# Hybrid layer: input projection, convolution, window and memory attention, output projection

A Trainium2 kernel in Tile, and a series of changes to it. Each change is traced through the code, then its result is given.

The input projection runs in three phases over blocks of 2 × 260 token columns. Phase 0's two plain blocks use eight products each, and all other blocks use the seven products of `PRODUCTS`, whose S and T operands are formed on VectorE by `w_sums`, `first_sums` and `t_sum`. Operands are split into a high and a low part so that TensorE accumulates three products into PSUM. `evict` then combines the banks into the `z` tiles of single-slot pools, and the `finish` jobs consume them one or two steps later through `pending`. Attention from chunk 1 on and the output projection follow in newly opened pools, with `start` and `late_start` interleaving attention units and sample stages with the output blocks. Tile dependences, slot counts, `tc.keep_in_program_order` and `tc.issue_after` order the work.

## The inputs

The reference program's inputs, by name, type and shape:

~~~text
x_prompt: float32 [1, 4096, 1024]
x_sample: float32 [8, 8, 1024]
mem_prompt: float32 [1, 256, 1024]
cache_win_k: float32 [1, 8, 128, 2, 64]
cache_win_v: float32 [1, 8, 128, 2, 64]
state_conv: float32 [1, 8, 2, 256]
cache_mem_k: float32 [1, 8, 256, 4, 64]
cache_mem_v: float32 [1, 8, 256, 4, 64]
norm_pre: float32 [1, 1024]
norm_post: float32 [1, 1024]
norm_mem: float32 [1, 1024]
w_in: float32 [1, 1024, 2816]
conv_w: float32 [1, 3, 256]
attn_sinks: float32 [1, 8]
w_mem_kv: float32 [1, 1024, 512]
w_out: float32 [1, 1024, 1024]
~~~

## The kernel

This version passes the check below. Parts that the changes do not touch are left out, as marked.

~~~python
from contextlib import ExitStack
import concourse.bass as bass
import concourse.tile as tile
from concourse import mybir
from concourse.masks import make_identity
from concourse._compat import with_exitstack
F32 = mybir.dt.float32
F32R = mybir.dt.float32r
U8 = mybir.dt.uint8
AF = mybir.ActivationFunctionType
ALU = mybir.AluOpType
AX = mybir.AxisListType
P = 128
D = 1024
KT = D // P
KH = KT // 2
HD = 64
NS = 64
NB = 8
NT = 4096 + NS
HW = 260
XR = 320
KR = 416
NBLK = NT // (2 * HW)
CT = 256
NCH = 4096 // CT
EPS = 1e-6
SCALE = 0.125
NEG = -3.0e38
PRODUCTS = (("A11", "B11"), ("A12", "B21"), ("S2", "T2"), ("S3", "T3"), ("S1", "T1"), ("S4", "B22"), ("A22", "T4"))
NP_ = len(PRODUCTS)
PHASES = (((8, 9), (14, 15), (16, 17), (12, 13)), ((0, 1), (2, 3), (4, 5), (6, 7)), ((10, 11), (18, 19), (20, 21)))
PLAIN_BLOCKS = 2
def f(ap):
    return ap.bitcast(F32)
@with_exitstack
def hybrid_layer(ctx: ExitStack, tc: tile.TileContext, a: dict):
    nc = tc.nc
    TE, V, S, G, DMA = nc.tensor, nc.vector, nc.scalar, nc.gpsimd, nc.sync
    const = ctx.enter_context(tc.tile_pool(name="const", bufs=1))
    tiny = ctx.enter_context(tc.tile_pool(name="tiny", bufs=3))
    gpre = const.tile([P, KT], F32, name="gpre")
    S.dma_start(gpre, a["gpre"])
    ident = const.tile([P, P], F32, name="ident")
    make_identity(nc, ident)
    mhalf = const.tile([P, 8], F32, name="mhalf")
    G.memset(mhalf, -0.5)
    gmem = const.tile([P, KT], F32, name="gmem")
    convw = const.tile([P, 2, 3], F32, name="convw")
    diag = const.tile([P, 2 * HW], F32, name="mix_s")
# ... lines 51 to 58 left out
    wa = ctx.enter_context(tc.tile_pool(name="wa", bufs=3 * NP_))
    pa = ExitStack()
    wb_stack = ExitStack()
    wb = wb_stack.enter_context(tc.tile_pool(name="wb", bufs=NP_, side="right"))
    psa = ExitStack()
    place = ctx.enter_context(tc.tile_pool(name="place", bufs=1)).tile([P, 2, KH, HW], F32, name="place")
    pads = [0]
    def pad(where, n, side="left"):
        pads[0] += 1
        where.enter_context(tc.tile_pool(name=f"pad{pads[0]}", bufs=1, side=side)).tile([P, n], F32, name=f"pad{pads[0]}")
    hxp = pa.enter_context(tc.tile_pool(name="hx", bufs=4))
    hp = pa.enter_context(tc.tile_pool(name="hp", bufs=2))
# ... lines 71 to 73 left out
    def z_pool(where, name, w=2):
        return where.enter_context(tc.tile_pool(name=name, bufs=1))
    def open_phase(ph):
        nonlocal tp, natp, pa2, pa1, wide
        wide = 0 if ph == 0 else 2
        if ph == 0:
            z = [z_pool(kept_z, f"z{n}") for n in range(4)]
            natp = own.enter_context(tc.tile_pool(name="nat", bufs=2))
# ... lines 82 to 86 left out
        else:
            tp = [own.enter_context(tc.tile_pool(name=f"t2{n}", bufs=3)) for n in "ab"]
            z = [z_pool(own, n) for n in ("z8", "z9", "y0", "y1", "z10", "y2")]
            zp[2], zp[1] = [z[0], z[1], z[4]], [z[2], z[3], z[5]]
        if ph < 2:
            tp = own.enter_context(tc.tile_pool(name=f"t{ph}", bufs=(7, 9)[ph]))
        if ph != 1:
            psa.close()
            bank = lambda name, bufs: psa.enter_context(tc.tile_pool(name=name, bufs=bufs, space=bass.MemoryType.PSUM))
# ... lines 96 to 101 left out
    def accumulator(i, w, name):
        tag = "xy"[i % 2]
        if pa1 is None:
            return pa2[tag].tile([P, 2, 512], F32, tag=tag, name=name)
        return pa1[tag, w].tile([P, w, 512], F32, tag="c", name=name)
    def z_tile(w, name):
        pool = zp[w].pop(0)
        used[w].append(pool)
        return pool.tile([P, w, 2, HW], F32, tag="z", name=name)
    def z_done(order):
        for w in zp:
            zp[w] += [used[w][i] for i in order if i < len(used[w])]
            used[w] = []
    late = []
    def flush():
        for fn in late:
            fn()
        late.clear()
    store_queue = [G]
    def store(dst, src):
        if store_queue[0] is G:
            G.dma_start(dst, src)
        else:
            late.append(lambda: DMA.dma_start(dst, src))
    def temp(name, which=None):
        if isinstance(tp, list):
            third["turn"] = 1 - third.get("turn", 0)
            return tp[third["turn"] if which is None else which].tile([P, 2 * HW], F32, tag="t", name=name)
        return tp.tile([P, wide + 2 * HW], F32, tag="t", name=name)
    def w_slot(qi, name):
        return (wa if qi < 3 else wb).tile([P, 2, 512], F32R, tag="w", name=name)
    def w_raw(pair, o):
        return a["w_in"][pair[int(o[1]) - 1]][:, 512 * (int(o[2]) - 1) : 512 * int(o[2])]
    def w_split(w, raw):
# ... lines 136 to 139 left out
    def w_load(ph, qi, o, queue=DMA):
        pair = PHASES[ph][qi]
        raw = temp(f"wr{ph}_{qi}{o}")[:, :512]
        queue.dma_start(raw, w_raw(pair, o) if o[0] == "A" else sd[pair][o])
        return raw
    def w_sums(pair, step, keep):
        t = sums_of.setdefault(pair, {})
        if step == 0:
            for o in ("A21", "A22", "A11", "A12"):
                t[o] = temp(f"ws{pair[0]}{o}")[:, :512]
                DMA.dma_start(t[o], w_raw(pair, o))
        elif step == 1:
            s1 = temp(f"ws{pair[0]}S1")[:, :512]
            V.tensor_tensor(s1, t["A21"], t["A22"], op=ALU.add)
            V.tensor_tensor(t["A22"], s1, t["A11"], op=ALU.subtract)
            keep("S2", t["A22"])
            V.tensor_tensor(t["A21"], t["A11"], t["A21"], op=ALU.subtract)
            keep("S3", t["A21"])
            keep("S1", s1)
        else:
            V.tensor_tensor(t["A12"], t["A12"], t["A22"], op=ALU.subtract)
            keep("S4", t["A12"])
    sums_of = {}
    def to_dram(pair):
        sd[pair] = {}
        def keep(o, t):
            sd[pair][o] = tc.dram_tile([P, 512], F32, name=f"sd{pair[0]}{o}")
            store(sd[pair][o], t)
        return keep
    def x_tile(ph, b, o):
        kept = () if ph + b == 0 else ("B11", "B21") if (ph, b) == (0, 1) else ("B12", "B22")
        return place[:, kept.index(o)] if o in kept else hxp.tile([P, KH, HW], F32, tag="hx", name=f"x{ph}_{b}{o}")
    def x_load(ph, b, o, parts=KH):
        kh, g0 = int(o[1]) - 1, (2 * b + int(o[2]) - 1) * HW
        t = x_tile(ph, b, o)
# ... lines 175 to 182 left out
    RG = 104
# ... lines 184 to 186 left out
    def rows_load(b, again=False):
        rows[b] = (temp(f"rb{b}")[:, : 2 * HW] if again else natp.tile([P, 2 * HW], F32, tag="rb", name=f"rb{b}"))
        DMA.dma_start(rows[b], rowd[b].partition_broadcast(P))
    def row_load(j):
        if j < 5 * NBLK:
            g = RG * j - NS
            if 2 <= j < 10 or 12 <= j < 14:
                t = (wa if j < 7 or j == 12 else wb).tile([P, 2, 512], F32, tag="w", name=f"nat{j}")
                t = nat[j] = t.rearrange("p a n -> p (a n)")
            else:
                t = nat[j] = natp.tile([P, D], F32, tag="nat", name=f"nat{j}")
# ... lines 198 to 202 left out
    def row_step():
# ... lines 204 to 207 left out
        if i == 0:
            nat["r"] = tiny.tile([P, 8], F32, tag="r", name=f"r{b}", bufs=3)
# ... lines 210 to 230 left out
    def rows_product(b):
        acc = rows[b]
        for half in range(2):
            TE.matmul(acc[:, half], ones[:RG], diag[:RG, HW * half : HW * half + HW], start=True, stop=True)
        rows[b] = natp.tile([P, 2 * HW], F32, tag="rb", name=f"rb{b}")
        S.copy(rows[b].rearrange("p (a n) -> p a n", a=2), acc)
# ... lines 237 to 249 left out
    def gain(x, o):
        for k in range(KH):
            in_turn(S.mul(x[:, k], x[:, k], gain_of(o, k)))
    def in_turn(ins):
        if store_queue[0] is DMA:
            tc.keep_in_program_order(ins)
# ... lines 256 to 260 left out
    def t_sum(ph, b, o):
        ops = xs[ph, b]
        if o in ("T1", "T2"):
            ops[o] = hxp.tile([P, KH, HW], F32, tag="hx", name=f"x{ph}_{b}{o}")
            x, y = ("B12", "B11") if o == "T1" else ("B22", "T1")
        else:
            x, y = ("B22", "B12") if o == "T3" else ("B21", "T2")
            ops[o] = ops["B12"] if o == "T3" else ops["B21"]
        ins = V.tensor_tensor(ops[o], ops[x], ops[y], op=ALU.subtract)
        if ph == 1:
            if store_queue[0] is DMA:
                tc.keep_in_program_order(ins)
            store(hd[b][o], ops[o])
    begins = {"hi": 48, "lo": 16}
    def split_tile(tag, name):
        n = begins[tag]
        return hp.tile([P, KH, XR], F32R, tag=tag, name=name)[:, :, n : n + HW]
    def split(src, name):
        hi, lo = split_tile("hi", f"hi{name}"), split_tile("lo", f"lo{name}")
        S.copy(hi, src)
        V.tensor_tensor(lo, src, f(hi), op=ALU.subtract)
        return hi, lo
    def product(w, h, bank, first=True, last=True):
        i = 0
        for k in range(KH):
            ks = slice(k * P, (k + 1) * P)
            for l, r in ((w[:, 0, ks], h[0][:, k]), (w[:, 0, ks], h[1][:, k]), (w[:, 1, ks], h[0][:, k])):
                TE.matmul(bank[:, :HW], l, r, start=first and i == 0, stop=last and i == 3 * KH - 1)
                i += 1
    def evict(p, banks, z1, z2):
# ... lines 291 to 308 left out
    def flat(z):
        return z.rearrange("p a n -> p (a n)")
# ... lines 311 to 337 left out
    def us_load():
        for ct in range(2):
            us_of.append(tiny.tile([P, NB, 10], F32, tag="us", name=f"us{ct}", bufs=2))
# ... lines 341 to 346 left out
    def finish_conv(b, ct, zc, zh, zg, zb):
# ... lines 348 to 362 left out
        ub_prev[ct] = tiny.tile([P, 2], F32, tag=f"tail{ct}", name=f"tail{b}_{ct}", bufs=2)
# ... lines 364 to 382 left out
    def finish(ph, b, zz, second):
        jobs = []
        for qi, pair in enumerate(PHASES[ph]):
            z, ct = zz[qi // 2][second][:, qi % 2], pair[second]
            if ct < 8:
                if not second and qi % 2:
                    jobs.append(lambda z=z, c=ct // 4: finish_conv_gate(b, c, z))
                elif second and qi % 2:
                    z1, z2 = zz[qi // 2]
                    zq = z1[:, 0], z2[:, 0], z1[:, 1], z2[:, 1]
                    jobs.append(lambda zq=zq, c=ct // 4: finish_conv(b, c, *zq))
            elif ct == 13:
                jobs.append(lambda z=z: finish_v(b, z))
            elif ct in (8, 9, 14, 15, 16, 17):
                idx = ct - 6 if ct < 12 else ct - 10
                jobs.append(lambda z=z, idx=idx: finish_gate(b, z, idx))
            else:
                idx = 0 if ct == 12 else ct - 9 if ct < 12 else ct - 15
                jobs.append(lambda z=z, idx=idx: finish_parts(b, z, idx, second))
        return jobs
# ... lines 403 to 407 left out
    ones = own.enter_context(tc.tile_pool(name="ones", bufs=1)).tile([P, P], F32, name="ones")
    G.memset(ones, 1.0)
    def h_load(i):
        if i < len(steps) and steps[i][0] == 2:
            ph, b, p = steps[i]
            o = PRODUCTS[p][1]
            t = hxp.tile([P, KH, HW], F32, tag="hx", name=f"x{ph}_{b}{o}")
            DMA.dma_start(t, hd[b][o])
            xs.setdefault((ph, b), {})[o] = t
    def h_split(i):
        if i < len(steps):
            ph, b, p = steps[i]
            o = PRODUCTS[p][1]
            hs[i] = split(xs[ph, b][o], f"{ph}_{b}{o}")
    def x_of(ph, b, o, parts=KH):
        if ph == 0 or b < PLAIN_BLOCKS:
            t = x_load(ph, b, o, parts)
        else:
            t = x_tile(ph, b, o)
            DMA.dma_start(t, hd[b][o])
        xs.setdefault((ph, b), {})[o] = t
    def x_gain(ph, b, o):
        if ph == 0 or b < PLAIN_BLOCKS:
            gain(xs[ph, b][o], o)
    def x_scale(ph, b, o):
        if ph == 0 or b < PLAIN_BLOCKS:
            scale(xs[ph, b][o], b, o)
# ... lines 435 to 437 left out
    def next_block(ph, b, p):
        nph, nb = (ph, b + 1) if b + 1 < NBLK else (ph + 1, 0)
        load = lambda o: lambda: x_of(nph, nb, o)
        ready = lambda o: lambda: x_ready(nph, nb, o)
        jobs = []
        if nph < 2:
            jobs += {0: "B11", 3: "B21 B12", 4: "B22"} .get(p, "").split() if ph == 0 else \
                    {0: "B11", 3: "B21", 4: "B12", 5: "B22"}.get(p, "").split()
            jobs = [load(o) for o in jobs]
        if ph == 0:
            jobs.insert(0, row_queue)
            if 1 <= p < 4:
                jobs.append(row_step)
        if p == 1 and nph == 1 and nb < PLAIN_BLOCKS:
            jobs.append(lambda: rows_load(nb, nb > 0))
        if nph < 2:
            jobs += [ready(o) for o in ({4: "B11", 5: "B21 B12", 6: "B22"} if ph == 0 else
                                        {4: "B11", 5: "B21", 6: "B12 B22"}).get(p, "").split()]
        if ph == 0 and 4 <= p < 6:
            jobs.append(row_step)
        if nph < 2:
            if p == 6:
                jobs.append(lambda: t_sum(nph, nb, "T1"))
        return jobs
    PLAIN = (("A21", "B11", "x"), ("A11", "B11", "y"), ("A22", "B21", "x"), ("A12", "B21", "y"),
             ("A21", "B12", "x"), ("A11", "B12", "y"), ("A22", "B22", "x"), ("A12", "B22", "y"))
    raw0, zz, pending, h0, kept = {}, {}, {}, {}, {}
    def x_split(b, o, meanwhile=lambda: None):
        x = xs[0, b][o]
        h0[b, o] = hi, lo = [split_tile(n, f"{n}0_{b}{o}") for n in ("hi", "lo")]
        for k in range(KH):
            if k == 1:
# ... lines 470 to 479 left out
    def first_sums(q, k):
        def again(o):
            t, w = temp(f"wa{q}{o}")[:, :512], ws[0, q, o]
            V.tensor_tensor(t, f(w[:, 0]), f(w[:, 1]), op=ALU.add)
            return t
        if k == 0:
            t21, t22 = again("A21"), again("A22")
            s1 = kept[q, "S1"] = temp(f"wa{q}S1")[:, :512]
            V.tensor_tensor(s1, t21, t22, op=ALU.add)
            t11 = again("A11")
            V.tensor_tensor(t22, s1, t11, op=ALU.subtract)
            V.tensor_tensor(t21, t11, t21, op=ALU.subtract)
            kept[q, "S2"], kept[q, "S3"] = t22, t21
        else:
            t12 = kept[q, "S4"] = again("A12")
            V.tensor_tensor(t12, t12, again("S2") if q == 3 else kept[q, "S2"], op=ALU.subtract)
    def first_fills(q, *os):
        for o in os:
            first_fill(o, q, kept[q, o])
    def z_rows(b, row):
        def one(z):
            z = z.rearrange("p a b n -> p a (b n)")
            V.tensor_tensor(z, z, rows[b].unsqueeze(1).to_broadcast([P, 2, 2 * HW]), op=ALU.mult)
        return [lambda z=zz[b][q][row]: one(z) for q in range(2)]
    def plain_jobs(b, s):
# ... lines 505 to 512 left out
        return {
# ... lines 514 to 519 left out
            (0, 6): lambda: [*parts(1, "B11"), *row, *fills(1, "S1", "S4"), *sums(3, 0), *row],
            (0, 7): lambda: [*row, *fills(3, "S2", "S3"), lambda: rows_diag()],
            (1, 0): lambda: [*parts(1, "B21"), *row, *row, lambda: rows_bank(0), lambda: rows_product(0), *z_rows(0, 1)],
            (1, 1): lambda: [*z_rows(0, 0), *done(0, 1), *row, *row],
            (1, 2): lambda: [*parts(1, "B12"), *done(0, 0), *fills(3, "S1"), *row],
            (1, 3): lambda: sums(2, 0),
            (1, 4): lambda: [*row, lambda: rows_diag(), lambda: rows_bank(2), *parts(1, "B22"), *gains(2, "B11"), *sums(2, 1),
                             *fills(2, "S2")],
            (1, 5): lambda: [lambda: rows_product(2), *fills(2, "S3"), *row, *fills(2, "S1"), *gains(2, "B21"), *fills(2, "S4"),
                             *row],
            (1, 6): lambda: [*scales(2, "B11"), *gains(2, "B12"), *scales(2, "B21", "B12"), *row],
            (1, 7): lambda: [lambda: h_split(0), *gains(2, "B22"), *scales(2, "B22"), lambda: t_sum(0, 2, "T1"), *row,
                             *z_rows(1, 1)],
        }[b, s]()
    def plain_loads(b, s):
        if s + b == 0:
            first_w("A22")
        for j in {(0, 0): (0,), (0, 1): (1,), (0, 2): (2, 3, 4), (0, 3): (5, 6, 7), (0, 4): (8, 9, 10), (0, 5): (11,),
                  (0, 7): (12, 13)}.get((b, s), ()):
            row_load(j)
        if (b, s) == (0, 1):
            first_w("A12")
        for nb, o in {(0, 1): [(0, "B12")], (0, 2): [(0, "B22")], (0, 3): [(1, "B11")], (0, 4): [(1, "B21")],
                      (0, 6): [(1, "B12")], (0, 7): [(1, "B22")], (1, 2): [(2, "B11")], (1, 3): [(2, "B21")],
                      (1, 4): [(2, "B12")], (1, 5): [(2, "B22")]}.get((b, s), ()):
            x_of(0, nb, o)
        row_queue()
    def plain_block(b):
        banks, zz[b] = {}, [[None, None], [None, None]]
        for s, (wo_, ho, tag) in enumerate(PLAIN):
            flush()
            plain_loads(b, s)
            jobs, done, adds = plain_jobs(b, s), 0, s % 4 > 1
            row, half = 1 - s % 2, s // 4
            for q in range(4):
                if q % 2 == 0 and not adds:
                    banks[q // 2, tag] = accumulator("xy".index(tag), 2, f"c0_{b}_{q}_{s}")
                product(ws[0, q, wo_], h0[b, ho], banks[q // 2, tag][:, q % 2], not adds, adds)
                if adds and q % 2:
                    if half == 0:
                        zz[b][q // 2][row] = z_tile(2, f"z0_{b}_{q}_{row}")
                    S.copy(zz[b][q // 2][row][:, :, half], banks[q // 2, tag][:, :, :HW])
                upto = len(jobs) * (q + 1) // 4
                for fn in jobs[done:upto]:
                    fn()
                done = upto
        z_done((0, 1, 2, 3))
# ... lines 567 to 571 left out
    S.mul(tiny.tile([P, 8], F32, tag="mx", name="table"), mhalf, 1.0)
# ... lines 573 to 575 left out
    warm = hp.tile([P, KH, XR], F32R, tag="lo", name="warm").rearrange("p k n -> p (k n)")
    G.memset(f(warm[:, : P + 512]), 1.0)
    for n in (416, 416, 416, 416, 512, 512, 512, 416):
        TE.matmul(idle[:, 0, :n], warm[:, :P], warm[:, P : P + n], start=True, stop=True)
    x_split(0, "B11", lambda: first_fill("A21", 0))
    for q in range(4):
        if q > 0:
            first_fill("A21", q)
        if q > 1:
            first_w("A11", q)
    DMA.dma_start(convw, a["convw"])
    for b in range(PLAIN_BLOCKS):
        plain_block(b)
    ends = finish(0, 1, zz[1], 1)
    pending[0] = [*ends[:2], *z_rows(1, 0), *ends[2:]]
    ends = finish(0, 1, zz[1], 0)
    pending[1], pending[2] = ends[:3], ends[3:]
    pending[3] = [lambda: first_sums(3, 1), lambda: first_fills(3, "S4")]
    right = ctx.enter_context(ExitStack())
    mem_stack = ExitStack()
    mss = const.tile([P, 4], F32, name="mss")
    third = {}
    def third_start():
        keep = right.enter_context(tc.tile_pool(name="memkv", bufs=1, side="right"))
        third["mk"] = keep.tile([P, 2, 4 * 256 + 32], F32R, name="mk")[:, :, : 4 * 256].rearrange("p a (h k) -> p a h k", k=256)
        third["mkv"] = keep.tile([P, 2, 512], F32, name="mkv")
        third["vt"] = keep.tile([P, P], F32, name="vt")
        sink, nsink = (keep.tile([P, 8], F32, name=n) for n in ("sink", "nsink"))
        third["sink"], third["nsink"] = sink, nsink
        wmask = third["wmask"] = keep.tile([P, 2, P], U8, name="wmask")
        negs = third["negs"] = keep.tile([P, 2, P], F32, name="negs")
# ... lines 607 to 611 left out
        third["pre"] = right.enter_context(tc.tile_pool(name="pre", bufs=1, side="right"))
        third["parts"] = third["pre"].tile([P, 12, CT], F32, tag="q", name="mparts").rearrange("p (a b) n -> p a (b n)", a=6)
        third["pre"].tile([P, 16], F32, tag="pad", name="padk")
        third["mrows"] = third["pre"].tile([P, 4, KR], F32, tag="k", name="mrows").rearrange("p a n -> p (a n)")
        third["mem"] = mem_stack.enter_context(tc.tile_pool(name="mem", bufs=3, side="right"))
        tc.keep_in_program_order(DMA.dma_start(gmem, a["gmem"]))
    def mem_load(k):
        xm = third["mem"].tile([P, 256], F32, tag="xm", name=f"xm{k}")
        DMA.dma_start(xm, a["memt"][:, k, :])
        wm = third["mem"].tile([P, 512], F32, tag="wm", name=f"wm{k}")
# ... lines 622 to 634 left out
    def mem_product(k):
        if k == 0:
            third["acc"] = [third["ps"].tile([P, 512], F32, tag="m", name=f"mem_acc{m}") for m in range(2)]
# ... lines 638 to 640 left out
        wh = third["mem"].tile([P, 512], F32R, tag="wh", name=f"wh{k}", bufs=1)
# ... lines 642 to 647 left out
    def mem_sum():
        if "sum" not in third:
            return
        k, xs, wh, wl = third.pop("sum")
        for m in range(2):
            ms = slice(m * P, (m + 1) * P)
            for i, (x, w) in enumerate(((0, wh), (1, wh), (0, wl))):
                tc.keep_in_program_order(TE.matmul(third["acc"][m], xs[:, x, ms], w, start=k + i == 0, stop=k == KT - 1 and i == 2))
# ... lines 656 to 661 left out
    def mem_keys():
        mk, mkv = third["mk"], third["mkv"]
        t = third["ps"].tile([P, 512], F32, tag="m", name="mkt").rearrange("p (j m k) -> p j m k", j=2, m=2)
# ... lines 665 to 674 left out
    def third_jobs(b, p):
        n = NP_ * (b - 1) + p
        jobs = []
        at = {4 * k // 3: k for k in range(KT)}
        if n in at:
            jobs.append(lambda: mem_load(at[n]))
        if n - 2 in at:
            jobs.append(lambda: mem_product(at[n - 2]))
        if n in (0, 3, 6, 9):
            jobs.append(lambda: mem_rows(n // 3))
        if n in (2, 5, 8, 11):
            jobs.append(lambda: mem_row_sums((n - 2) // 3))
        if n == 12:
            jobs.append(mem_rms)
        if n == 13:
            jobs.append(mem_out)
        if n == 14:
            jobs.append(mem_keys)
        if n == 15:
            jobs.append(first_chunk)
        if n > 15 and third["chunk"]:
            jobs.append(third["chunk"].pop(0))
        elif n > 15 and len(chunks) == 1:
            jobs.append(lambda: chunk_load(1))
        return jobs
    def first_chunk():
        mem_stack.close()
        third["work"] = mem_stack.enter_context(tc.tile_pool(name="work", bufs=5, side="right"))
# ... lines 703 to 711 left out
    raws = {}
    def next_load(nph, q, o, dst=None):
        if dst is None:
            raws[q, o] = w_load(nph, q, o)
        else:
            raws[q, o] = dst
            DMA.dma_start(dst, w_raw(PHASES[nph][q], o) if o[0] == "A" else sd[PHASES[nph][q]][o])
    def next_fill(nph, q, o):
        ws[nph, q, o] = w_slot(q, f"w{nph}_{q}{o}")
        w_split(ws[nph, q, o], raws.pop((q, o)))
    def next_loads(o, rows_place=False):
        jobs = []
        for h in range(2):
            def pair(h=h):
                t = natp.tile([P, D], F32, tag="nat", name=f"wn{h}{o}") if rows_place else None
# ... lines 727 to 733 left out
    def wo_load(j):
        h, k = divmod(j, KT)
        if 10 <= j < 14:
            if j % 2 == 0:
                third["raw"] = hxp.tile([P, KH, HW], F32, tag="hx", name=f"wor{j}").rearrange("p k n -> p (k n)")
            wo_raw[j] = third["raw"][:, 512 * (j % 2) : 512 * (j % 2) + 512]
        else:
            wo_raw[j] = third["work"].tile([P, 512], F32, tag="u", name=f"wor{j}")
        DMA.dma_start(wo_raw[j], a["w_out"][k][:, 512 * h : 512 * h + 512])
    def wo_split(j):
        h, k = divmod(j, KT)
        wo[k][h] = wa.tile([P, 2, 512], F32R, tag="w", name=f"wo{k}_{h}")
        w_split(wo[k][h], wo_raw.pop(j))
    last = NBLK - 1
    SWITCH = {(0, last - 1, 6): lambda: next_loads("A11", True),
# ... lines 749 to 753 left out
              (1, 0, 3): lambda: [*next_fills("S1"), *next_loads("A22")],
              (1, 0, 4): lambda: next_fills("S4"),
              (1, 0, 5): lambda: next_fills("A22")}
    def gains_load():
        third["gpost"] = wa.tile([P, 2, 512], F32, tag="w", name="gpost").rearrange("p a n -> p (a n)")
        DMA.dma_start(third["gpost"], a["gpost"].partition_broadcast(P))
    def input_projection():
        for i, (ph, b, p) in enumerate(steps):
            if ph > 0 and b == 0 and p == 0:
                h_split(i + 1)
                for fn in pending.pop(i, ()):
                    fn()
                flush()
                in_order.close()
                store_queue[0] = DMA
                own.close()
                if ph == 2:
                    kept_z.close()
                    wb_stack.close()
                open_phase(ph)
                if ph == 2:
                    third_start()
            quads = range(len(PHASES[ph]))
            flush()
            h_load(i + 3)
            if ph == 0 or b > 0 or p > 0:
                h_split(i + 1)
            jobs = list(pending.pop(i, ()))
            if ph < 2 and p < 3:
                jobs.insert(0, lambda: t_sum(ph, b, f"T{p + 2}"))
            if ph < 2:
                jobs += next_block(ph, b, p)
            if (ph, b, p) == (0, last, 2):
                jobs.append(us_load)
            if ph == 2:
                jobs += third_jobs(b, p)
            if (ph, b) in sums_at and p in (2, 3, 4):
                jobs.append(lambda pair=sums_at[ph, b], k=p - 2: w_sums(pair, k, sums_to[pair]))
            if i > 0 and steps[i - 1][0] == 1 and steps[i - 1][1] == NBLK - 1:
                o = PRODUCTS[steps[i - 1][2]][0]
                for q in range(len(PHASES[2])):
                    load, fill = lambda q=q, o=o: next_load(2, q, o), lambda q=q, o=o: next_fill(2, q, o)
                    if o in ("S4", "A22"):
                        pending.setdefault(i + 1, []).append(load)
                        pending.setdefault(i + 3, []).append(fill)
                    else:
                        jobs.append(load)
                        pending.setdefault(i + 1, []).append(fill)
            if ph == 2 and b == last:
                for j in ((0, 1, 2), (3, 4), (5, 6, 7), (8, 9, 10, 11), (12, 13, 14, 15), (), ())[p]:
                    jobs.append(lambda j=j: wo_load(j))
                    pending.setdefault(i + (3 if j in (10, 11) else 2), []).append(lambda j=j: wo_split(j))
                if p == 1:
                    pending.setdefault(i + 1, []).append(gains_load)
                if p == 4:
                    jobs.append(blocks[0].split)
# ... lines 810 to 814 left out
            for q in quads:
                w = min(2, len(quads) - q // 2 * 2)
                if q % 2 == 0:
                    if p < 2:
                        zz[b][q // 2][1 - p] = z_tile(w, f"z{ph}_{b}_{q}_{1 - p}")
                    acc = accumulator(i, w, f"c{ph}_{b}_{q}_{p}")
                product(ws[ph, q, PRODUCTS[p][0]], hs[i], acc[:, q % 2])
                if q % 2 == w - 1:
                    evict(p, acc, *zz[b][q // 2])
                upto = len(jobs) * (q + 1) // len(quads)
                for fn in jobs[done:upto]:
                    fn()
                done = upto
            mem_sum()
            if p == NP_ - 1:
                z_done((0, 2, 1, 3) if ph == 1 else (2, 3, 0, 1) if ph == 0 else (1, 0))
            if p >= 5:
                ends = finish(ph, b, zz[b], p - 5)
                now = 2 if ph == 0 and b < NBLK - 1 else 1 if ph == 1 and b == 0 else len(ends)
                pending.setdefault(i + 1, []).extend(ends[:now])
                pending.setdefault(i + 2, []).extend(ends[now:])
        for i in sorted(pending):
            for fn in pending[i]:
                fn()
        flush()
    chunks = {}
    def open_attention():
        nonlocal ps, mixp, places, vp, bp, bq, yp
        own.close()
        mem_stack.close()
        psa.close()
        pa.close()
        ps = {tag: ctx.enter_context(tc.tile_pool(name=f"ps{tag}", bufs=1 if tag == "pv" else 2, space=bass.MemoryType.PSUM))
              for tag in ("s", "t", "z", "pv")}
        vp = ctx.enter_context(tc.tile_pool(name="vp", bufs=5, side="right"))
        yp = ctx.enter_context(tc.tile_pool(name="yp", bufs=2, side="right"))
        bq = att.enter_context(tc.tile_pool(name="bq", bufs=1))
        places = {tag: att.enter_context(tc.tile_pool(name=tag, bufs=1 if tag == "yn" else 2))
                  for tag in ("sm", "p", "yn", "pt", "pv")}
        pad(att, 16)
        keys = att.enter_context(tc.tile_pool(name="keys", bufs=1))
        places["xpt"] = att.enter_context(tc.tile_pool(name="xpt", bufs=2))
        bp = {"k": keys, "vT": att.enter_context(tc.tile_pool(name="vT", bufs=1)), "q": bq}
        mixp = att.enter_context(tc.tile_pool(name="mixp", bufs=1))
        late = att.enter_context(tc.tile_pool(name="late", bufs=1))
        third["neg"] = late.tile([P, 4, 192], F32, name="sneg")
        third["scol"] = late.tile([P, 2], F32, name="scol")
        third["zs"] = late.tile([P, 14, NS], F32, name="zs")
        DMA.dma_start(third["neg"], a["smask"])
        DMA.dma_start(third["scol"][:, 0:1], a["sinkcol"])
    ps = mixp = places = vp = bp = bq = yp = None
    att = ctx.enter_context(ExitStack())
    def psum(tag, name):
        if ps is None:
            return third["ps"].tile([P, 512], F32, tag="m", name=name)
        if tag == "pv":
            return ps[tag].tile([P, 2, 512], F32, tag=tag, name=name)[:, 0]
        return ps[tag].tile([P, 512], F32, tag=tag, name=name)
    def work(shape, tag, name):
        if ps is None:
            return third["work"].tile(shape, F32, tag="u", name=name)
        return places[tag].tile(shape, F32, tag=tag, name=name)
    class Pipe:
        def __init__(self):
            self.waiting, self.due, self.t = [], {}, 0
        def add(self, pair):
            left, right, both = pair
            self.waiting += [(left, None), (right, both)]
        def start(self):
            values, transposes, factors = self.due.pop(self.t, ([], [], []))
            at = lambda n: self.due.setdefault(self.t + n, ([], [], []))
            if self.waiting:
                unit, both = self.waiting.pop(0)
                next(unit)
                at(1)[2].append(unit)
                at(2)[1].append(unit)
                if both is not None:
                    at(3)[0].append(both)
            for fn in values:
                fn()
            for unit in (*transposes, *factors):
                next(unit, None)
            self.t += 1
        def drain(self):
            while self.waiting or self.due:
                self.start()
    def both_values(o, left, right):
        n = len(left)
        for i in range(n):
# ... lines 904 to 907 left out
    class Chunk:
# ... lines 909 to 914 left out
        def load_keys(self):
            c, t0 = self.c, self.t0
            self.kst = self.pool("k").tile([P, 4, KR], F32R, tag="k", name=f"kst{c}")[:, :, : P + CT]
# ... lines 918 to 924 left out
            self.vT = self.pool("vT").tile([P, CT], F32, tag="vT", name=f"vT{c}")
            DMA.dma_start(self.vT, vd[:, self.ts])
        def load_queries(self):
            self.q = self.pool("q").tile([P, 12, CT], F32R, tag="q", name=f"q{self.c}")
            for part in range(2):
                for hh in range(2):
                    half = hh if part == 0 else 1 - hh
                    G.dma_start(self.q[half * 64 : half * 64 + 64, hh::2, :],
                                  qd[part, 1:7, hh * 64 : hh * 64 + 64, self.ts].rearrange("j p n -> p j n"))
        def load_mix(self):
            if self.c % 3 == 0:
                self.mix = place.rearrange("p a k n -> p (a k n)")[:, : KT * CT].rearrange("p (k n) -> p k n", k=KT)
            else:
                self.mix = (yp if self.c % 3 == 2 else mixp).tile([P, KT, CT], F32, tag="mix", name=f"mix{self.c}", bufs=1)
            DMA.dma_start(self.mix, md[:, :, self.ts].rearrange("k p n -> p k n"))
        def values(self, vt_prev):
            c = self.c
            self.vts = [vt_prev]
            for i in range(2):
                if c == 0:
                    vt = third["vt"] if i else third["work"].tile([P, P], F32, tag="v", name="vt0_0", bufs=1)
                else:
                    vt = vp.tile([P, P], F32, tag="v", name=f"vt{c}_{i}")
                self.vts.append(vt)
                if c == 0:
                    self.value(i, psum("t", f"vtp{c}_{i}")[:, 0:P])
# ... lines 951 to 959 left out
        def cross_pair(self, j, band_values):
            c, pts = self.c, [[], []]
            def both():
                banks = ps["pv"].tile([P, 2, 512], F32, tag="pv", name=f"wo{c}_{j}") if c else None
# ... lines 964 to 971 left out
        def cross_unit(self, h, pts):
# ... lines 973 to 975 left out
            mx, nm, den, rd = (tiny.tile([P, 4], F32, tag=n, name=f"x{n}{c}_{h}") for n in ("mx", "nm", "den", "rd"))
# ... lines 977 to 1022 left out
        def window_unit(self, i, kvh, steps):
# ... lines 1024 to 1035 left out
            mx = tiny.tile([P, 4], F32, tag="mx", name=f"wmx{b}_{kvh}")
            V.tensor_reduce(mx, sm, axis=AX.X, op=ALU.max)
            nm = tiny.tile([P, 4], F32, tag="nm", name=f"wnm{b}_{kvh}")
            V.scalar_tensor_tensor(nm, mx, -SCALE, third["nsink"][:, 4 * kvh : 4 * kvh + 4], op0=ALU.mult, op1=ALU.min)
            es = tiny.tile([P, 4], F32, tag="es", name=f"wes{b}_{kvh}")
            V.tensor_tensor(es, nm, third["sink"][:, 4 * kvh : 4 * kvh + 4], op=ALU.add)
            S.activation(es, es, AF.Exp)
            den = tiny.tile([P, 4], F32, tag="den", name=f"wden{b}_{kvh}")
# ... lines 1044 to 1047 left out
            rd = tiny.tile([P, 4], F32, tag="rd", name=f"wrd{b}_{kvh}")
# ... lines 1049 to 1089 left out
    def sample_mem(bh):
        zs, nb = third["zs"], NB // 2
        big = (bq, third["pre"])[bh].tile([P, 12, CT], F32, tag="q", name=f"sq{bh}")
        km, (p, on, pt) = big[:, 0:8].rearrange("p (a b) n -> p a b n", a=2), (big[:, i] for i in (8, 9, 10))
        qb = big[:, 11].rearrange("p (j b c) -> p j b c", j=2, b=nb)
        vm = (mixp, yp)[bh].tile([P, KT, CT], F32, tag="mix", name=f"svm{bh}", bufs=1).rearrange("p (a b) n -> p a b n", a=2)
# ... lines 1096 to 1111 left out
        mx, nm, den, rd = (tiny.tile([P, 4], F32, tag=n, name=f"sm{n}{bh}") for n in ("mx", "nm", "den", "rd"))
# ... lines 1113 to 1141 left out
    def sample_window():
        zs = third["zs"]
        keys = bp["k"].tile([P, 4, KR], F32, tag="k", name="skc").rearrange("p a n -> p (a n)")[:, : 4 * (P + CT)]
# ... lines 1145 to 1148 left out
        msk = bp["vT"].tile([P, 4 * CT], U8, tag="vT", name="smask")[:, : 4 * 192].rearrange("p (a n) -> p a n", a=4)
# ... lines 1150 to 1159 left out
        values = third["pre"].tile([P, 4, KR], F32, tag="k", name="svc").rearrange("p a n -> p (a n)")[:, : 4 * (P + CT)]
        vc = values[:, : NB * P].rearrange("p (b k) -> p b k", b=NB)
        DMA.dma_start(vc, a["cwv"])
        vn = vp.tile([P, P], F32, tag="v", name="svn")[:64]
# ... lines 1164 to 1183 left out
        mx = tiny.tile([P, 4], F32, tag="mx", name="swmx")
# ... lines 1185 to 1187 left out
        nm = tiny.tile([P, 4], F32, tag="nm", name="swnm")
        V.tensor_scalar(nm, mx, -SCALE, scol[:, 1:2], op0=ALU.mult, op1=ALU.min)
        es = tiny.tile([P, 4], F32, tag="es", name="swes")
        S.activation(es, nm, AF.Exp, bias=scol[:, 0:1])
        den = tiny.tile([P, 4], F32, tag="den", name="swden")
# ... lines 1193 to 1195 left out
        rd = tiny.tile([P, 4], F32, tag="rd", name="swrd")
# ... lines 1197 to 1218 left out
        tc.keep_in_program_order(DMA.dma_start(a["o_kn"], zs[:, 4:6, :]))
        tc.keep_in_program_order(DMA.dma_start(a["o_kc"], a["cwk_nat"]))
        tc.keep_in_program_order(DMA.dma_start(a["o_vc"], a["cwv_nat"]))
        yield
    class Block:
        def __init__(self, b):
            self.b, self.m = b, NS if b == 32 else P
        def load(self):
            b, m = self.b, self.m
            self.xr = yp.tile([P, D], F32, tag="xr", name=f"xr{b}")
            DMA.dma_start(self.xr[:m], a["x_s"] if b == 32 else a["x_p"][b * P : (b + 1) * P, :])
        def split(self):
            parts = lambda n: wa.tile([P, 2, 512], F32R, tag="w", name=n).rearrange("p a (b n) -> p (a b) n", n=P)
            b = self.b
            if b == 32:
                hi = mixp.tile([P, KT, CT], F32R, tag="mix", name="mh_s", bufs=1)[:, :, :P]
                S.copy(hi[:, :, 0:NS], mix_s)
                V.tensor_tensor(hi[:, :, NS:P], mix_s, f(hi[:, :, 0:NS]), op=ALU.subtract)
                self.hl = [hi]
                return
            src = chunks[b // 2].mix[:, :, (b % 2) * P : (b % 2) * P + P]
            hi, lo = parts(f"mh{b}"), parts(f"ml{b}")
            S.copy(hi, src)
            V.tensor_tensor(lo, src, f(hi), op=ALU.subtract)
            self.hl = [hi, lo]
        def run(self, last, start, split, starts):
            b, m = self.b, self.m
            yn = work([P, D], "yn", f"yn{b}")
            dst = a["o_ys"] if b == 32 else a["o_yp"][b * P : (b + 1) * P, :]
            st = tiny.tile([P, 4], F32, tag="ms", name=f"yst{b}")
            parts = [(0, 512), (512, 768), (768, D)] if last else [(0, 512), (512, D)]
            for p, (c0, c1) in enumerate(parts):
                if p == 1:
                    split()
                acc = psum("z", f"y{b}_{p}")[:, : c1 - c0]
                j, passes = 0, 3 if m == P else 2
                for k in range(KT):
                    if k in starts:
                        start()
                    for l, r in ((0, 0), (1, 0), (0, 1)) if m == P else ((0, 0), (0, 1)):
                        TE.matmul(acc, self.hl[l][:, k], wo[k][c0 // 512][:, r, c0 % 512 : c0 % 512 + c1 - c0], start=j == 0, stop=j == passes * KT - 1)
                        j += 1
                if m < P:
                    S.copy(yn[:m, c0:c1], acc[m : 2 * m])
                    V.tensor_tensor(acc[:m], acc[:m], yn[:m, c0:c1], op=ALU.add)
                end = last and p == 2
                if not end:
                    V.tensor_tensor(yn[:m, c0:c1], acc[:m], gpost[:m, c0:c1], op=ALU.mult)
                S.activation((psum("t", "sq") if end else acc)[:m, : c1 - c0], acc[:m], AF.Square, scale=float(D) ** -0.5, accum_out=st[:m, p : p + 1])
                if last and p == 1:
                    V.tensor_tensor(st[:m, 0:1], st[:m, 0:1], st[:m, 1:2], op=ALU.add)
            p = len(parts) - 1
            V.tensor_scalar(st[:m, 3:4], st[:m, 0:1], st[:m, p : p + 1], EPS, op0=ALU.add, op1=ALU.add)
            G.tensor_tensor(st[:m, 3:4], st[:m, 3:4], mhalf[:m, 0:1], op=ALU.pow)
            if last:
                V.tensor_tensor(yn[:m, 768:D], acc[:m], gpost[:m, 768:D], op=ALU.mult)
            for cs in (slice(0, 512), slice(512, D)) if last else (slice(0, D),):
                V.scalar_tensor_tensor(self.xr[:m, cs], yn[:m, cs], st[:m, 3:4], self.xr[:m, cs], op0=ALU.mult, op1=ALU.add)
                DMA.dma_start(dst[:, cs], self.xr[:m, cs])
    blocks = [Block(b) for b in (*range(31), 32, 31)]
    input_projection()
    open_attention()
    chunks[1].load_mix()
    blocks[0].load()
    blocks[1].load()
    gpost = third["gpost"]
    units = [8]
    def start():
        c, n = divmod(units[0], 8)
        units[0] += 1
        if n == 0 and c < NCH:
            for pair in chunks[c].pairs():
                pipe.add(pair)
        pipe.start()
        if n == 0 and c < NCH:
            chunks[c].values(chunks[c - 1].vts[2])
        if n == 0:
            chunk_load(c + 1)
        if n == 4 and c + 1 < NCH:
            chunks[c + 1].load_mix()
    def run(i, start, starts=(2, 6)):
        def split():
            if i + 1 < len(blocks) and blocks[i + 1].b != 32:
                blocks[i + 1].split()
        if i != 1:
            split()
        if i + 2 < len(blocks):
            blocks[i + 2].load()
        if blocks[i].b == 32:
            blocks[i].split()
        blocks[i].run(i == len(blocks) - 1, start, split if i == 1 else lambda: None, starts)
# ... lines 1310 to 1315 left out
    def late_start():
        start()
        if quarter[0] == 0:
            sample_tokens()
        for stage in sample_at.get(quarter[0], ()):
            next(stage, None)
        quarter[0] += 1
    for i in range(31):
        run(i, late_start if i >= 26 else start, (0, 2, 4, 6) if i < 2 else (2, 6))
    for stage in stages:
        for _ in stage:
            pass
    run(31, lambda: None)
    run(32, lambda: None)
    att.close()
_OUTS = {
    "o_yp": (4096, 1024), "o_ys": (64, 1024), "o_memk": (256, 256), "o_memv": (256, 256),
    "o_convp": (2, 128, 2), "o_convs": (2, 128, 8, 2), "o_kp": (128, 128), "o_vp": (128, 128),
    "o_kn": (128, 2, 64), "o_kc": (8, 120 * 128), "o_vc": (8, 120 * 128),
}
def _layout(np, i):
    x_p = i["x_prompt"][0]
    x_s = i["x_sample"].reshape(64, 1024)
    def tr(x):
        return x.T.reshape(8, 128, -1).transpose(1, 0, 2)
# ... lines 1341 to 1367 left out
    o["sinkcol"] = np.tile(np.repeat(i["attn_sinks"][0], 8), 2).reshape(128, 1)
# ... lines 1369 to 1387 left out
def kernel(**inputs):
# ... lines 1389 to 1396 left out
    for name, arr in lay.items():
        arrays[f"in_{name}"] = arr
        args[name] = nc.dram_tensor(f"in_{name}", arr.shape, _mybir.dt.from_np(arr.dtype), kind="ExternalInput").ap()
    for name, shape in _OUTS.items():
        args[name] = nc.dram_tensor(name, shape, _mybir.dt.float32, kind="ExternalOutput").ap()
# ... lines 1402 to 1423 left out
~~~

## The check

Each version is built for the chip and then run in the instruction-level simulator with its race detector on. The run must end, and the outputs must be finite and agree with the reference within bounds. A version can fail by a data race (a PSUM bank conflict among them), a semaphore race, a deadlock, NaN or inf, wrong values, a read of memory that it has not written, or a refusal by the build. The simulator fills memory that was never written with NaN and refuses most reads of bytes that still belong to an earlier tile. Tile gives a tile its slot at its first write; tiles of one tag take their slots in the order in which the code first writes them, while other ready work may be reordered; a deadlock over slots is found when the kernel is built.

## Change 1, to the kernel above

This one passes the check and is taken as given; some later changes start from it.

~~~diff
--- before.py
+++ after.py
@@ -150,7 +150,7 @@
                 DMA.dma_start(t[o], w_raw(pair, o))
         elif step == 1:
             s1 = temp(f"ws{pair[0]}S1")[:, :512]
-            V.tensor_tensor(s1, t["A21"], t["A22"], op=ALU.add)
+            in_turn(V.tensor_tensor(s1, t["A21"], t["A22"], op=ALU.add))
             V.tensor_tensor(t["A22"], s1, t["A11"], op=ALU.subtract)
             keep("S2", t["A22"])
             V.tensor_tensor(t["A21"], t["A11"], t["A21"], op=ALU.subtract)
@@ -456,7 +456,7 @@
         if ph == 0 and 4 <= p < 6:
             jobs.append(row_step)
         if nph < 2:
-            if p == 6:
+            if p == 6 and (nph, nb) != (1, 0):
                 jobs.append(lambda: t_sum(nph, nb, "T1"))
         return jobs
     PLAIN = (("A21", "B11", "x"), ("A11", "B11", "y"), ("A22", "B21", "x"), ("A12", "B21", "y"),
@@ -587,9 +587,9 @@
     for b in range(PLAIN_BLOCKS):
         plain_block(b)
     ends = finish(0, 1, zz[1], 1)
-    pending[0] = [*ends[:2], *z_rows(1, 0), *ends[2:]]
+    pending[0], held = [*ends[:2], *z_rows(1, 0)], ends[2:]
     ends = finish(0, 1, zz[1], 0)
-    pending[1], pending[2] = ends[:3], ends[3:]
+    pending[1], pending[2] = [*held, *ends[:3]], ends[3:]
     pending[3] = [lambda: first_sums(3, 1), lambda: first_fills(3, "S4")]
     right = ctx.enter_context(ExitStack())
     mem_stack = ExitStack()
@@ -761,6 +761,8 @@
         for i, (ph, b, p) in enumerate(steps):
             if ph > 0 and b == 0 and p == 0:
                 h_split(i + 1)
+                if ph == 1:
+                    t_sum(1, 0, "T1")
                 for fn in pending.pop(i, ()):
                     fn()
                 flush()
@@ -788,14 +790,15 @@
             if ph == 2:
                 jobs += third_jobs(b, p)
             if (ph, b) in sums_at and p in (2, 3, 4):
-                jobs.append(lambda pair=sums_at[ph, b], k=p - 2: w_sums(pair, k, sums_to[pair]))
+                at = 0 if (ph, p) == (1, 3) else len(jobs)
+                jobs.insert(at, lambda pair=sums_at[ph, b], k=p - 2: w_sums(pair, k, sums_to[pair]))
             if i > 0 and steps[i - 1][0] == 1 and steps[i - 1][1] == NBLK - 1:
                 o = PRODUCTS[steps[i - 1][2]][0]
                 for q in range(len(PHASES[2])):
                     load, fill = lambda q=q, o=o: next_load(2, q, o), lambda q=q, o=o: next_fill(2, q, o)
                     if o in ("S4", "A22"):
                         pending.setdefault(i + 1, []).append(load)
-                        pending.setdefault(i + 3, []).append(fill)
+                        pending.setdefault(i + (3 if o == "S4" else 4), []).append(fill)
                     else:
                         jobs.append(load)
                         pending.setdefault(i + 1, []).append(fill)
@@ -860,8 +863,6 @@
         third["neg"] = late.tile([P, 4, 192], F32, name="sneg")
         third["scol"] = late.tile([P, 2], F32, name="scol")
         third["zs"] = late.tile([P, 14, NS], F32, name="zs")
-        DMA.dma_start(third["neg"], a["smask"])
-        DMA.dma_start(third["scol"][:, 0:1], a["sinkcol"])
     ps = mixp = places = vp = bp = bq = yp = None
     att = ctx.enter_context(ExitStack())
     def psum(tag, name):
@@ -936,7 +937,7 @@
                 self.mix = place.rearrange("p a k n -> p (a k n)")[:, : KT * CT].rearrange("p (k n) -> p k n", k=KT)
             else:
                 self.mix = (yp if self.c % 3 == 2 else mixp).tile([P, KT, CT], F32, tag="mix", name=f"mix{self.c}", bufs=1)
-            DMA.dma_start(self.mix, md[:, :, self.ts].rearrange("k p n -> p k n"))
+            return DMA.dma_start(self.mix, md[:, :, self.ts].rearrange("k p n -> p k n"))
         def values(self, vt_prev):
             c = self.c
             self.vts = [vt_prev]
@@ -1226,7 +1227,7 @@
         def load(self):
             b, m = self.b, self.m
             self.xr = yp.tile([P, D], F32, tag="xr", name=f"xr{b}")
-            DMA.dma_start(self.xr[:m], a["x_s"] if b == 32 else a["x_p"][b * P : (b + 1) * P, :])
+            return DMA.dma_start(self.xr[:m], a["x_s"] if b == 32 else a["x_p"][b * P : (b + 1) * P, :])
         def split(self):
             parts = lambda n: wa.tile([P, 2, 512], F32R, tag="w", name=n).rearrange("p a (b n) -> p (a b) n", n=P)
             b = self.b
@@ -1278,9 +1279,10 @@
     blocks = [Block(b) for b in (*range(31), 32, 31)]
     input_projection()
     open_attention()
-    chunks[1].load_mix()
-    blocks[0].load()
-    blocks[1].load()
+    tc.keep_in_program_order(blocks[0].load())
+    tc.keep_in_program_order(chunks[1].load_mix())
+    behind = att.enter_context(ExitStack())
+    behind.enter_context(tc.issue_after(tc.keep_in_program_order(blocks[1].load()).ins))
     gpost = third["gpost"]
     units = [8]
     def start():
@@ -1321,12 +1323,16 @@
             next(stage, None)
         quarter[0] += 1
     for i in range(31):
+        if i == 20:
+            tc.keep_in_program_order(DMA.dma_start(third["neg"], a["smask"]))
+            tc.keep_in_program_order(DMA.dma_start(third["scol"][:, 0:1], a["sinkcol"]))
         run(i, late_start if i >= 26 else start, (0, 2, 4, 6) if i < 2 else (2, 6))
     for stage in stages:
         for _ in stage:
             pass
     run(31, lambda: None)
     run(32, lambda: None)
+    behind.close()
     att.close()
 _OUTS = {
     "o_yp": (4096, 1024), "o_ys": (64, 1024), "o_memk": (256, 256), "o_memv": (256, 256),
~~~

## Change 2, on top of change 1

~~~diff
--- before.py
+++ after.py
@@ -798,7 +798,7 @@
                     load, fill = lambda q=q, o=o: next_load(2, q, o), lambda q=q, o=o: next_fill(2, q, o)
                     if o in ("S4", "A22"):
                         pending.setdefault(i + 1, []).append(load)
-                        pending.setdefault(i + (3 if o == "S4" else 4), []).append(fill)
+                        pending.setdefault(i + 3, []).append(fill)
                     else:
                         jobs.append(load)
                         pending.setdefault(i + 1, []).append(fill)
@@ -1279,10 +1279,9 @@
     blocks = [Block(b) for b in (*range(31), 32, 31)]
     input_projection()
     open_attention()
-    tc.keep_in_program_order(blocks[0].load())
-    tc.keep_in_program_order(chunks[1].load_mix())
-    behind = att.enter_context(ExitStack())
-    behind.enter_context(tc.issue_after(tc.keep_in_program_order(blocks[1].load()).ins))
+    chunks[1].load_mix()
+    blocks[0].load()
+    blocks[1].load()
     gpost = third["gpost"]
     units = [8]
     def start():
@@ -1323,16 +1322,12 @@
             next(stage, None)
         quarter[0] += 1
     for i in range(31):
-        if i == 20:
-            tc.keep_in_program_order(DMA.dma_start(third["neg"], a["smask"]))
-            tc.keep_in_program_order(DMA.dma_start(third["scol"][:, 0:1], a["sinkcol"]))
         run(i, late_start if i >= 26 else start, (0, 2, 4, 6) if i < 2 else (2, 6))
     for stage in stages:
         for _ in stage:
             pass
     run(31, lambda: None)
     run(32, lambda: None)
-    behind.close()
     att.close()
 _OUTS = {
     "o_yp": (4096, 1024), "o_ys": (64, 1024), "o_memk": (256, 256), "o_memv": (256, 256),
~~~

The change returns the `A22` fill to three steps later, drops the ordering around the first attention loads, and removes the two loads traced at `i == 20`. Two things are to be checked: whether the `A22` fill finds its raw tiles loaded and `wa` slots free at the earlier step, and whether `third["neg"]` and `third["scol"]` are still written before `sample_window` reads them.

For `A22`, `steps[i - 1]` is phase 1's last product, so its three loads enter `pending[i + 1]` and its fills `pending[i + 3]`; `raws[q, o]` is set two steps before `next_fill` pops it. `w_slot` sends quads 0 to 2 to `wa`, which has 3 × 7 = 21 slots. Phase 1's 21 weights there are read only by phase 1's products, all traced by then, and phase 2 fills 21. The first place holds.

In the version it starts from, `third["neg"]` and `third["scol"][:, 0:1]` are loaded at `i == 20`, before `late_start` takes over at `i >= 26`. The diff deletes both loads and adds none. `open_attention` still creates the tiles in `late`, but a tile gets a slot only at its first write.

When `sample_window` reads `third["neg"]`, in a line left out, nothing has written the tile, and its bytes are at best what the pools closed before `late` opened, `own` with phase 2's `z` tiles among them, left there. `scol[:, 0:1]` is a second unwritten read. The simulator refuses the mask read; a chip would mask with leftovers.

Verdict: it reads memory that it has not written, or goes out of bounds.

Result: the version read memory that it had not written, or went out of bounds.

~~~text
RuntimeError: Attempt to read data for sbuf tensor sneg_11986 (id: 1125) accessed memory that's potentially conflicting with
  - z2_6_0_1_11089 (line 110, id: 1031)
  - z2_7_0_0_11543 (line 110, id: 1077)
~~~

## Change 3, on top of change 1

~~~diff
--- before.py
+++ after.py
@@ -763,6 +763,7 @@
                 h_split(i + 1)
                 if ph == 1:
                     t_sum(1, 0, "T1")
+                    t_sum(1, 0, "T2")
                 for fn in pending.pop(i, ()):
                     fn()
                 flush()
@@ -781,7 +782,7 @@
             if ph == 0 or b > 0 or p > 0:
                 h_split(i + 1)
             jobs = list(pending.pop(i, ()))
-            if ph < 2 and p < 3:
+            if ph < 2 and p < 3 and (ph, b, p) != (1, 0, 0):
                 jobs.insert(0, lambda: t_sum(ph, b, f"T{p + 2}"))
             if ph < 2:
                 jobs += next_block(ph, b, p)
@@ -937,7 +938,7 @@
                 self.mix = place.rearrange("p a k n -> p (a k n)")[:, : KT * CT].rearrange("p (k n) -> p k n", k=KT)
             else:
                 self.mix = (yp if self.c % 3 == 2 else mixp).tile([P, KT, CT], F32, tag="mix", name=f"mix{self.c}", bufs=1)
-            return DMA.dma_start(self.mix, md[:, :, self.ts].rearrange("k p n -> p k n"))
+            DMA.dma_start(self.mix, md[:, :, self.ts].rearrange("k p n -> p k n"))
         def values(self, vt_prev):
             c = self.c
             self.vts = [vt_prev]
@@ -1280,9 +1281,9 @@
     input_projection()
     open_attention()
     tc.keep_in_program_order(blocks[0].load())
-    tc.keep_in_program_order(chunks[1].load_mix())
     behind = att.enter_context(ExitStack())
     behind.enter_context(tc.issue_after(tc.keep_in_program_order(blocks[1].load()).ins))
+    chunks[1].load_mix()
     gpost = third["gpost"]
     units = [8]
     def start():
~~~

The change traces phase 1's first `T2` sum at the phase switch instead of as a step job, and places `chunks[1].load_mix()` after `blocks[1].load()`, inside `issue_after`. Two things are to be checked: whether `t_sum(1, 0, "T2")` runs once, with `B22` and `T1` final and an `hx` slot available, and whether the `mix` load can issue behind `blocks[1].load()` without a cyclic wait.

At the switch into (1, 0, 0) the new line runs `T2` directly behind `T1`, and the guard `(ph, b, p) != (1, 0, 0)` drops the one job that built it, so a single `T2` remains. `B22` lies in `place`; its ready job belongs to step (0, last, 6), traced earlier. `hx` has 4 slots, and block (1, 0) needs 4: `B11`, `B21`, `T1`, `T2`. `T2` takes the slot that remains of the last block's four `hx` tiles, whose latest reader, the split for `T4`, which lies in `B21`'s tile, is traced in (0, last, 5). The first place holds.

`blocks[0]` and `blocks[1]` take the 2 `xr` slots of `yp`, and chunk 1 takes the one `mix` slot of the new `mixp`, since 1 % 3 = 1. `issue_after` adds an edge from the mix load to block 1's load, both on `DMA`. That load copies `a["x_p"]` into `xr` and needs nothing from `mix`, so no edge returns. The edge orders issue only, which suffices: the two share no bytes, and `mix`'s readers, traced later, depend on the tile.

Verdict: it passes the check.

Result: the version passed the check.

## Change 4, to the kernel above

~~~diff
--- before.py
+++ after.py
@@ -150,7 +150,7 @@
                 DMA.dma_start(t[o], w_raw(pair, o))
         elif step == 1:
             s1 = temp(f"ws{pair[0]}S1")[:, :512]
-            V.tensor_tensor(s1, t["A21"], t["A22"], op=ALU.add)
+            in_turn(V.tensor_tensor(s1, t["A21"], t["A22"], op=ALU.add))
             V.tensor_tensor(t["A22"], s1, t["A11"], op=ALU.subtract)
             keep("S2", t["A22"])
             V.tensor_tensor(t["A21"], t["A11"], t["A21"], op=ALU.subtract)
@@ -275,10 +275,12 @@
     def split_tile(tag, name):
         n = begins[tag]
         return hp.tile([P, KH, XR], F32R, tag=tag, name=name)[:, :, n : n + HW]
-    def split(src, name):
+    def split(src, name, pinned=False):
         hi, lo = split_tile("hi", f"hi{name}"), split_tile("lo", f"lo{name}")
         S.copy(hi, src)
-        V.tensor_tensor(lo, src, f(hi), op=ALU.subtract)
+        ins = V.tensor_tensor(lo, src, f(hi), op=ALU.subtract)
+        if pinned:
+            in_turn(ins)
         return hi, lo
     def product(w, h, bank, first=True, last=True):
         i = 0
@@ -456,7 +458,7 @@
         if ph == 0 and 4 <= p < 6:
             jobs.append(row_step)
         if nph < 2:
-            if p == 6:
+            if p == 6 and (nph, nb) not in ((1, 0), (1, 1)):
                 jobs.append(lambda: t_sum(nph, nb, "T1"))
         return jobs
     PLAIN = (("A21", "B11", "x"), ("A11", "B11", "y"), ("A22", "B21", "x"), ("A12", "B21", "y"),
@@ -528,7 +530,7 @@
             (1, 5): lambda: [lambda: rows_product(2), *fills(2, "S3"), *row, *fills(2, "S1"), *gains(2, "B21"), *fills(2, "S4"),
                              *row],
             (1, 6): lambda: [*scales(2, "B11"), *gains(2, "B12"), *scales(2, "B21", "B12"), *row],
-            (1, 7): lambda: [lambda: h_split(0), *gains(2, "B22"), *scales(2, "B22"), lambda: t_sum(0, 2, "T1"), *row,
+            (1, 7): lambda: [lambda: h_split(0), *gains(2, "B22"), *scales(2, "B22"), *row,
                              *z_rows(1, 1)],
         }[b, s]()
     def plain_loads(b, s):
@@ -587,9 +589,12 @@
     for b in range(PLAIN_BLOCKS):
         plain_block(b)
     ends = finish(0, 1, zz[1], 1)
-    pending[0] = [*ends[:2], *z_rows(1, 0), *ends[2:]]
+    left, held = z_rows(1, 0), ends[2:]
+    pending[0] = [*ends[:2], lambda: t_sum(0, 2, "T1"), lambda: t_sum(0, 2, "T2"), left[0]]
     ends = finish(0, 1, zz[1], 0)
-    pending[1], pending[2] = ends[:3], ends[3:]
+    pending[1] = [lambda: t_sum(0, 2, "T3"), *held, ends[0], left[1], *ends[1:3]]
+    behind_products = {1: [lambda: h_split(3)]}
+    pending[2] = ends[3:]
     pending[3] = [lambda: first_sums(3, 1), lambda: first_fills(3, "S4")]
     right = ctx.enter_context(ExitStack())
     mem_stack = ExitStack()
@@ -761,6 +766,8 @@
         for i, (ph, b, p) in enumerate(steps):
             if ph > 0 and b == 0 and p == 0:
                 h_split(i + 1)
+                if ph == 1:
+                    t_sum(1, 0, "T1")
                 for fn in pending.pop(i, ()):
                     fn()
                 flush()
@@ -776,10 +783,13 @@
             quads = range(len(PHASES[ph]))
             flush()
             h_load(i + 3)
-            if ph == 0 or b > 0 or p > 0:
+            if (ph == 0 or b > 0 or p > 0) and i != 2:
                 h_split(i + 1)
+            if (ph, b, p) == (1, 1, 0):
+                t_sum(1, 1, "T1")
+                x_scale(1, 1, "B22")
             jobs = list(pending.pop(i, ()))
-            if ph < 2 and p < 3:
+            if ph < 2 and p < 3 and i > 1:
                 jobs.insert(0, lambda: t_sum(ph, b, f"T{p + 2}"))
             if ph < 2:
                 jobs += next_block(ph, b, p)
@@ -788,14 +798,15 @@
             if ph == 2:
                 jobs += third_jobs(b, p)
             if (ph, b) in sums_at and p in (2, 3, 4):
-                jobs.append(lambda pair=sums_at[ph, b], k=p - 2: w_sums(pair, k, sums_to[pair]))
+                at = 0 if (ph, p) == (1, 3) else len(jobs)
+                jobs.insert(at, lambda pair=sums_at[ph, b], k=p - 2: w_sums(pair, k, sums_to[pair]))
             if i > 0 and steps[i - 1][0] == 1 and steps[i - 1][1] == NBLK - 1:
                 o = PRODUCTS[steps[i - 1][2]][0]
                 for q in range(len(PHASES[2])):
                     load, fill = lambda q=q, o=o: next_load(2, q, o), lambda q=q, o=o: next_fill(2, q, o)
                     if o in ("S4", "A22"):
                         pending.setdefault(i + 1, []).append(load)
-                        pending.setdefault(i + 3, []).append(fill)
+                        pending.setdefault(i + (3 if o == "S4" else 4), []).append(fill)
                     else:
                         jobs.append(load)
                         pending.setdefault(i + 1, []).append(fill)
@@ -825,6 +836,8 @@
                 for fn in jobs[done:upto]:
                     fn()
                 done = upto
+            for fn in behind_products.get(i, ()):
+                fn()
             mem_sum()
             if p == NP_ - 1:
                 z_done((0, 2, 1, 3) if ph == 1 else (2, 3, 0, 1) if ph == 0 else (1, 0))
@@ -860,8 +873,6 @@
         third["neg"] = late.tile([P, 4, 192], F32, name="sneg")
         third["scol"] = late.tile([P, 2], F32, name="scol")
         third["zs"] = late.tile([P, 14, NS], F32, name="zs")
-        DMA.dma_start(third["neg"], a["smask"])
-        DMA.dma_start(third["scol"][:, 0:1], a["sinkcol"])
     ps = mixp = places = vp = bp = bq = yp = None
     att = ctx.enter_context(ExitStack())
     def psum(tag, name):
@@ -936,7 +947,7 @@
                 self.mix = place.rearrange("p a k n -> p (a k n)")[:, : KT * CT].rearrange("p (k n) -> p k n", k=KT)
             else:
                 self.mix = (yp if self.c % 3 == 2 else mixp).tile([P, KT, CT], F32, tag="mix", name=f"mix{self.c}", bufs=1)
-            DMA.dma_start(self.mix, md[:, :, self.ts].rearrange("k p n -> p k n"))
+            return DMA.dma_start(self.mix, md[:, :, self.ts].rearrange("k p n -> p k n"))
         def values(self, vt_prev):
             c = self.c
             self.vts = [vt_prev]
~~~

The change retimes block sums, splits, `finish` jobs and weight work, adds an `x_scale` call for `B22` of block (1, 1), and moves or drops some loads. Two things are to be checked: whether `third["neg"]` and `third["scol"]` are written before `sample_window` reads them, and whether `B22` of that block is scaled exactly once, counting `x_ready`, before `T2` reads it.

In the kernel, `open_attention` ends with `DMA.dma_start(third["neg"], a["smask"])` and `DMA.dma_start(third["scol"][:, 0:1], a["sinkcol"])`. The diff removes both lines and adds no load elsewhere. The allocations from `late` stay, but a tile gets its slot at its first write, and `sneg` now has none before `sample_window` reads it. `open_attention` has closed `own`, and with it phase 2's `z` pools, before it opens `late`. `late_start` begins the sample stages at `i >= 26`; `sample_window` then reads `third["neg"]`, in a line left out, over bytes that nothing has written since `late` opened, and the simulator refuses. `bias=scol[:, 0:1]` is another unwritten read, met later because `es` follows `nm` and `mx`, which come after masking.

`x_scale(1, 1, "B22")` is traced ahead of step (1, 1, 0)'s jobs, the first of which is the `T2` sum that reads `B22`, so this call's scaling precedes `T2`. The body of `x_ready` is left out, so whether `B22` is scaled a second time cannot be read here, but the number of scalings alters values only and gives `sneg` no write. The run stops at the mask read before any output is compared; a chip would use a leftover mask.

Verdict: it reads memory that it has not written, or goes out of bounds.

Result: the version read memory that it had not written, or went out of bounds.

~~~text
RuntimeError: Attempt to read data for sbuf tensor sneg_11988 (id: 1125) accessed memory that's potentially conflicting with
  - z2_6_0_1_11091 (line 110, id: 1031)
  - z2_7_0_0_11545 (line 110, id: 1077)
~~~
